# A change to a kernel

A Trainium2 kernel in raw Bass. Each change is traced through the code before it is run; then its result is given, and at the end why.

## The inputs

From the reference program:

~~~python
D_MODEL = 1024
BATCH = 1
SEQ = 1024
DEPTH = 1
DEC_BATCH = 1
DEC_SEQ = 64
PAST_LEN = 512
CHUNK = 64
D_LRU = 512
N_LRU_HEADS = 8
LRU_HEAD_DIM = D_LRU // N_LRU_HEADS
CONV_WIDTH = 4
LRU_C = 8.0
D_S5 = 512
S5_GROUP = 16
N_S5_GROUPS = D_S5 // S5_GROUP
S5_STATE = 64
D_MIX = D_LRU + D_S5
D_IN = 2 * D_LRU + D_S5
PEER_HEADS = 8
PEER_NKEYS = 128
PEER_EXPERTS = PEER_NKEYS * PEER_NKEYS
PEER_DQ = 256
PEER_TOPK = 16
PEER_BLOCK = 256
EPS = 1e-6
kernel_name = "hybrid_rglru_s5_peer_stream_step"
~~~

The reference program's inputs, by name, type and shape:

~~~text
x_prompt: float32 [1, 1024, 1024]
x_sample: float32 [1, 64, 1024]
cache_conv: float32 [1, 1, 3, 512]
state_lru: float32 [1, 1, 512]
state_s5_re: float32 [1, 1, 32, 64]
state_s5_im: float32 [1, 1, 32, 64]
c_prompt: float32 [1, 1024]
c_sample: float32 [1, 1024]
w_ada: float32 [1, 1024, 6144]
b_ada: float32 [1, 6144]
norm1: float32 [1, 1024]
norm2: float32 [1, 1024]
w_in: float32 [1, 1024, 1536]
conv_w: float32 [1, 4, 512]
conv_b: float32 [1, 512]
lru_wa: float32 [1, 8, 64, 64]
lru_ba: float32 [1, 512]
lru_wx: float32 [1, 8, 64, 64]
lru_bx: float32 [1, 512]
lru_lam: float32 [1, 512]
s5_a_re: float32 [1, 32, 64]
s5_a_im: float32 [1, 32, 64]
s5_log_dt: float32 [1, 32]
s5_b_re: float32 [1, 32, 64, 16]
s5_b_im: float32 [1, 32, 64, 16]
s5_c_re: float32 [1, 32, 16, 64]
s5_c_im: float32 [1, 32, 16, 64]
s5_d: float32 [1, 512]
s5_w_glu: float32 [1, 512, 512]
s5_b_glu: float32 [1, 512]
gn_lru: float32 [1, 512]
gn_s5: float32 [1, 512]
w_out: float32 [1, 1024, 1024]
peer_wq: float32 [1, 1024, 2048]
peer_keys: float32 [1, 8, 2, 128, 128]
peer_u: float32 [1, 16384, 1024]
peer_v: float32 [1, 16384, 1024]
norm_f: float32 [1024]
~~~

## The kernel

This version passes the check below. Parts that the changes do not touch are left out, as marked.

~~~python
from contextlib import ExitStack
import concourse.bass as bass
from concourse import mybir
F32 = mybir.dt.float32
F32R = mybir.dt.float32r
U32 = mybir.dt.uint32
ALU = mybir.AluOpType
ACT = mybir.ActivationFunctionType
AX = mybir.AxisListType
P = 128
DM = 1024
DK = DM // P
SEQ, DSEQ = 1024, 64
NT = SEQ + DSEQ
L = 8
NC, NCS = SEQ // L, DSEQ // L
DL = 512
ML = DL // P
DIN = 3 * DL
CW = 4
LRU_C = 8.0
G, GS, SP = 32, 16, 64
PAIRS = G // 2
HEADS, TOPK, NKEYS = 8, 16, 128
NTILE = 9
EPS = 1e-6
SLOTS = NC + 1 + NCS + 1
SFLAT = PAIRS * SLOTS
CHUNKS = [(0, 3, 384), (3, 3, 384), (6, 2, 320)]
NS = 4
NSC = NS * P
ND = NT - NSC
NB = ND // 64
DCHUNKS = [(0, 5, 320), (5, 4, 256)]
NROWS = P * P
STEPS = NS * P // 8
TWO_PI = 6.283185307179586
MAGIC = 12582912.0
NEG = -3.0e38
NLINK = 20
NCAND = 4 * 16 + 12 * 4
PACK = {}
_at = 0
for _n, _w in (("cT", 16), ("norm1", 8), ("norm2", 8), ("conv_w", 16), ("conv_b", 4), ("ba", 4), ("bx", 4),
               ("lam", 4), ("bglu", 4), ("gnl", 4), ("gns", 4), ("h0", 4), ("cache", 12), ("are", 16), ("aim", 16),
               ("ldt", 16), ("s0re", 16), ("s0im", 16), ("bre", 256), ("bim", 256), ("cre", 256), ("cim", 256),
               ("wa", 512), ("wx", 512)):
    PACK[_n] = (_at, _at + _w)
    _at += _w
NPACK = _at
ARENA = 49936
PRM = 49936
W1 = NC + 1 + NCS
NMOD = 32
X0, HT, WZ, WU = 0, 9216, 17920, 26112
WADA = (9216, 13312, 30208, 34304)
OC, K0, XR, TMP1152, JUNK0, BADA = 38400, 17920, 43008, 43008, 44160, 47360
BBW, PWW, PWR, DDG, TMP256 = 48112, 48624, 48912, 49168, 49680
EE, XRTMP, UT_, US_, U8_ = 0, 4416, 30464, 34848, 26112
VV, T1, T2, MD = (4416, 6624), 35360, 43008, 45216
XAP, XAS, XC, GA, TT = 26112, 8832, 0, 43760, 26112
RG, IG, TG, HS, YL = 9216, 13568, 17920, 0, 17920
WGLU, MODB = 22272, (35360, 4416, 6464)
MROW, MROW0, GYT, YS5, SQ = 38400, 17920, 26112, 34848, (9216, 13568)
WOUT, X1, MT, JUNK3 = (4416, 39200), 22272, 31488, 32512
G1B, G2B = 43760, 45808
XN2, H2T = 0, 9216
IALL, PICK, WQ, KEYS, QT, SB, WK = 17920, 21376, 27136, 31232, 33280, 35456, 37760
CAND, CW2, D1, D0 = 38016, 40320, 42624, 44928
TURN = (4608, 5632, 6656, 7680, 23296, 24320, 47232, 48256)
HHI, HLO, RING, UR, UH, YSP, GATE, UVI, HROW = 0, 4608, 9216, 17408, 19456, 21504, 25600, 26112, 27136
PQ, CB, ITR = 9216, 31232, 47616
YB, WR, CBD, VR = 31232, 35840, 40448, 42752
XL, NF, JUNK4, G2L = 0, 17408, 18432, 19456
def trunk(nc, A, O):
    with ExitStack() as ctx:
        def sb(name, shape, dt=F32):
            return ctx.enter_context(nc.sbuf_tensor(name, shape, dt))
        def sem(name):
            return ctx.enter_context(nc.semaphore(name))
        base = nc.sbuf_base
        base += -base % 32
        arena = sb("arena", [P, ARENA + NPACK])
        def placed(name, off, n):
            return nc.alloc_sbuf_tensor_at(name, [P, n], F32, offset=base + 4 * off)
        h2_buf, wq_buf = placed("h2", H2T, 8704), placed("wq", WQ, 4096)
        turn_buf = [placed(f"u_turn{b}", at, 1024) for b, at in enumerate(TURN)]
        u_in_buf, v_in_buf, c_in_buf = placed("u_raw", UR, 2048), placed("v_rows", VR, 8192), placed("c_raw", CBD, 2304)
        w_in_buf, y_sum_buf = placed("w", WR, 4608), placed("y_sum", YB, 4608)
        ring_buf, h_rows, y_rows = placed("ring", RING, 8192), placed("h_rows", HROW, 4096), placed("y_rows", YSP, 4096)
        gates = placed("gates", GATE, 512)
        x1_buf, norm_f_buf = placed("x1", XL, 9216), placed("norm_f", NF, 1024)
        square_buf, g2_buf = placed("square", JUNK4, 1024), placed("g2_row", G2L, 1024)
        def rounded(name, off, n):
            return nc.alloc_sbuf_tensor_at(name, [P, n], F32R, offset=base + 4 * off)
        h_hi, h_lo = rounded("h_hi", HHI, 4608), rounded("h_lo", HLO, 4608)
        u_hi, u_lo = rounded("u_hi", UH, 2048), rounded("u_lo", UR, 2048)
        prm = placed("prm", PRM, NPACK)
        ident = sb("ident", [P, P])
        ones = sb("ones", [P, 1])
        iota = sb("iota", [P, P])
        mcol = sb("mcol", [P, 48, 2])
        csil = sb("csil", [P, 16])
        a1 = sb("a1", [P, DK, 2])
        a2 = sb("a2", [P, DK, 2])
        s5c = sb("s5c", [P, 24, PAIRS])
        ssq = sb("ssq", [P, 4 * NTILE])
        lrc = sb("lrc", [P, 24])
        fin = sb("fin", [P, 72])
        rms3 = sb("rms3", [P, 30])
        rms4 = sb("rms4", [P, 30])
        ps = [ctx.enter_context(nc.psum_tensor(f"ps{i}", [P, 512], F32)) for i in range(8)]
        coef = nc.dram_tensor("coef_dram", (64, P, NB, 2, 64), F32, kind="Internal").ap()
        u_table = nc.dram_tensor("u_table", (NROWS, DM), F32, kind="Internal").ap()
        k0d = nc.dram_tensor("k0_dram", (GS, 4096), F32, kind="Internal").ap()
        yd = nc.dram_tensor("y_dram", (8, GS, 4, L, W1), F32, kind="Internal").ap()
        g2d = nc.dram_tensor("g2_dram", (P, DM), F32, kind="Internal").ap()
        x1d = nc.dram_tensor("x1_dram", (P, 9216), F32, kind="Internal").ap()
        def ar(off, n, parts=P):
            return arena[0:parts, off:off + n]
        def seg(buf, off, n, parts=P):
            return buf[0:parts, off:off + n]
        def par(name, parts=P):
            return prm[0:parts, PACK[name][0]:PACK[name][1]]
        ddg = ar(DDG, DL, GS)
# ... lines 126 to 130 left out
        at = PICK
# ... lines 132 to 141 left out
        def iall(a, n, t0, nt, h):
            v = ar(IALL + 1152 * a + P * t0, P * nt, n).rearrange("p (t j) -> p t j", t=nt)
            return v[:, :, bass.ds(TOPK * h, TOPK)]
        def itc(a, b, n, k):
            return ar(ITR + ND * a, ND)[:, bass.ds(64 * b + n, k)]
# ... lines 147 to 149 left out
        def slot(n):
            return seg(ring_buf, 1024 * n, 1024)
        S = {}
        def s(name):
            if name not in S:
                S[name] = sem(name)
            return S[name]
        plan, where = [], {}
        def jobs(stage, n, who):
            for i in range(n):
                where[stage, i] = len(plan)
                plan.append(who(i) if callable(who) else who)
# ... lines 162 to 185 left out
        def empties(upto, e):
            return sum(p == e for p in plan[:upto])
        def bank_for(pe, stage, i):
            j = where[stage, i]
            if j >= 8:
                pe.wait_ge(emptied[plan[j - 8]], empties(j - 7, plan[j - 8]))
            return ps[j % 8]
        def filled(eng, stage, i):
            j = where[stage, i]
            eng.wait_ge(bank_full, j + 1)
            return ps[j % 8]
        def stage_emptied(eng, stage, n=None):
            upto = where[stage, (n or n_stage[stage]) - 1] + 1
            for e in ("act", "dve"):
                if empties(upto, e):
                    eng.wait_ge(emptied[e], empties(upto, e))
        block = ctx.enter_context(nc.Block())
        def group(q, e):
            return 8 * (q // 2) + 2 * e + q % 2
        def y_groups(q):
            return [2 * n + q // 6 for n in range(3 * (q % 6), min(3 * (q % 6) + 3, PAIRS))]
        ut = ar(UT_, G * W1).rearrange("p (g n) -> p g n", g=G)
        def cols(t):
            return (t * P, P) if t < 8 else (SEQ, DSEQ)
# ... lines 210 to 225 left out
        def _(sp):
            def load(dst, src, name, n=16):
                sp.dma_start(dst, src).then_inc(s(name), n)
            load(prm[:, :], A["pack"], "params_in")
            load(ar(BADA, P, 48), A["b_ada"][0].rearrange("(j p) -> j p", p=P), "b_ada_in")
# ... lines 231 to 256 left out
            def load_mod(n):
                load(ar(MODB[n % 3], 2048).rearrange("p (k n) -> p k n", k=8),
                     wv[:, :, 2048 + 256 * n:2048 + 256 * n + 256], f"w_ada_in{n % 3}")
# ... lines 260 to 264 left out
            for j in range(L):
                load(tv[GS * j:GS * j + GS, :, GS * j:P], kv[:, :, 0:P - GS * j], "toeplitz_in")
            sp.wait_ge(bank_full, where["z", 23] + 1)
            load(ar(WGLU, 2048).rearrange("p (k n) -> p k n", k=4), A["w_glu"].rearrange("(k p) n -> p k n", p=P),
                 "w_glu_in")
            sp.wait_ge(bank_full, where["y", 11] + 1)
            sp.wait_ge(s("fin_ready"), 1)
            load_mod(1)
            load_mod(2)
            for n in range(3, NMOD // 2):
                if n % 2 == 0:
                    sp.wait_ge(bank_full, where["modB", (n - 3) // 2] + 1)
                else:
                    sp.wait_ge(s("mod_done"), (n - 3) // 2 + 1)
                load_mod(n)
            stage_emptied(sp, "y")
            sp.wait_ge(s("fin_ready"), 2)
            sp.dma_start(O["fin"], fin[:, :]).then_inc(s("states_out"), 16)
            stage_emptied(sp, "modT")
            for half in range(2):
                load(ar(WOUT[half], 4096).rearrange("p (k n) -> p k n", k=4),
                     A["w_out"][512 * half:512 * half + 512].rearrange("(k p) n -> p k n", p=P), "w_out_in")
            stage_emptied(sp, "g1")
            sp.dma_start(g2d, ar(G2B, 1024)).then_inc(s("g2_out"), 16)
            sp.wait_ge(s("ys5_ready"), ML)
            load(ar(X1, 8192).rearrange("p (k d) -> p k d", k=8), A["xp"], "x_again_in")
            load(ar(X1 + 8192, 1024, DSEQ), A["xs"], "x_again_in")
            sp.wait_ge(s("g2_out"), 16)
            sp.wait_ge(s("x1_ready"), NTILE)
            sp.dma_start(x1d[:, 0:8192], ar(X1, 8192)).then_inc(s("x1_out"), 16)
            sp.dma_start(x1d[0:DSEQ, 8192:9216], ar(X1 + 8192, 1024, DSEQ)).then_inc(s("x1_out"), 16)
            sp.wait_ge(s("x1_out"), 32)
            stage_emptied(sp, "h2T")
            load(ar(KEYS, 2048), A["keys"], "keys_in")
            for h in range(2):
                load(seg(wq_buf, 2048 * h, 2048), A["wq"][h], f"wq_in{h}")
            for r in range(5):
                load(turn_buf[r][:, :], A["ut"][r], f"ut_in{r}")
            def turn_table(i, first=False, last=False):
                for r in range(32):
                    b = r % 8
                    sp.wait_ge(s("ut_moved"), 64 * i + 2 * r + 2)
                    sp.dma_start(u_table[bass.ds(4096 * i + P * r, P), :], turn_buf[b][:, :]).then_inc(
                        s(f"table_out{b}"), 16)
                    if not (last and r >= 27):
                        b = (r + 5) % 8
                        if not (first and r < 3):
# ... lines 312 to 323 left out
            def store_block(b, buf):
                sp.wait_ge(s("c_moved"), 16 * b + 16)
                sp.dma_start(coef[:, :, bass.ds(b, 1), :, :].rearrange("g p b e n -> p g (b e n)"),
                             ar(CB + 8192 * buf, 8192).rearrange("p (g n) -> p g n", g=64)).then_inc(
                    s(f"coef_out{buf}"), 16)
# ... lines 329 to 339 left out
            def load_u(t, e):
                sp.wait_ge(s("s_bank_full"), 4 * t + 2 * e - 2)
                load(seg(u_in_buf, 1024 * e, 1024), A["ut"][bass.ds(2 * t + e, 1)].rearrange("t p n -> (t p) n"),
                     f"u_in{e}")
            def load_c(t, u):
                load(seg(c_in_buf, 1152 * u, 1152), coef[bass.ds(t, 1)].rearrange("t p b e n -> (t p) (b e n)"),
                     f"c_in{u}")
            def load_v(t, r):
                load(seg(v_in_buf, 2048 * r, 2048), A["vt"][bass.ds(t, 1)].rearrange("t p n -> (t p) n"), f"v_in{r}")
            def load_step(t, r, first=False):
                load_u(t, 0)
                sp.wait_ge(s("w_weighed"), 4 * t - 4)
                load_c(t, r % 2)
                load_u(t, 1)
                if not first:
                    sp.wait_ge(s("v_bank_full"), 8 * t - 8 * (r % 2) - 16)
                load_v(t, r)
# ... lines 357 to 381 left out
        def _(pool):
# ... lines 383 to 396 left out
                def lk(ins):
                    cnt[0] += 1
                    ins.then_inc(s("decode_chain"), 1)
                    pool.wait_ge(s("decode_chain"), 11 * h + cnt[0])
# ... lines 401 to 434 left out
            def u_rest_of(t, e):
                o = 1024 * e
                pool.wait_ge(s(f"u_hi_ready{e}"), t + 1)
                nc.gpsimd.tensor_tensor(u_lo[:, o:o + 1024], seg(u_in_buf, o, 1024),
                                        u_hi[:, o:o + 1024].bitcast(F32), ALU.subtract).then_inc(
                    s(f"u_lo_ready{e}"), 1)
            def u_rest(t):
                for e in range(2):
                    u_rest_of(t, e)
            pool.wait_ge(s("picksT_moved"), 6)
            u_rest(0)
            v_table = A["vt"].rearrange("t p (e d) -> (t p e) d", e=2)
            def gather(n, table, at):
                nc.gpsimd.indirect_dma_start(
                    out=slot(n), out_offset=None, in_=table,
                    in_offset=bass.IndirectOffsetOnAxis(ap=uvi[:, at:at + 1], axis=0)).then_inc(s(f"ring_in{n}"), 16)
            def u_row(g, p):
                if 8 * g + p >= 4:
                    pool.wait_ge(s("u_rows_done"), 8 * g + p - 3)
                gather(2 * (p % 4), u_table, 16 * g + p)
            def v_row(g, p):
                if 8 * g + p >= 4:
                    pool.wait_ge(s("v_rows_done"), 8 * g + p - 3)
                gather(2 * (p % 4) + 1, v_table, 16 * g + 8 + p)
# ... lines 459 to 469 left out
        def _(pe):
            mm = nc.tensor.matmul
            full = lambda ins: ins.then_inc(bank_full, 1)
            pe.wait_ge(s("csil_ready"), 1)
            cs = csil[:, :].rearrange("p (k s) -> p k s", s=2)
# ... lines 475 to 478 left out
            for n in range(4):
# ... lines 480 to 484 left out
                full(last)
            def rows_to_columns(stage, rows_of, at, n_cols):
                stage_emptied(pe, rows_of)
                b = bank_for(pe, stage, 0)
                for n in range(n_cols):
                    last = mm(b[:, 2 * n:2 * n + 2], ar(at + P * n, P, 2), ident[0:2, 0:2], start=True, stop=True)
                full(last)
            rows_to_columns("modA", "mod", MROW0, 16)
            def turn(stage, nd, src, srcs):
                for j in range(nd):
                    for q in range(3):
                        b = bank_for(pe, stage, 3 * j + q)
                        if q < 2:
                            for t in range(4):
                                last = nc.tensor.transpose(b[:, P * t:P * t + P], src(4 * q + t, j), ident[:, :])
                        else:
                            last = nc.tensor.transpose(b[:, 0:DSEQ], srcs(j), ident[0:DSEQ, 0:DSEQ])
                        full(last)
# ... lines 503 to 597 left out
            for q in range(6):
                b = bank_for(pe, "g1", q)
                for n in range(4):
                    j = (16 if q < 4 else 40) + 4 * (q % 2) + n
                    g = q // 2 % 2
                    last = mm(b[:, P * n:P * n + P], mcol[:, j, g:g + 1].to_broadcast([P, P]), ident[:, :],
                              start=True, stop=True)
                full(last)
            pe.wait_ge(s("gy_in"), 16 * 8)
            pe.wait_ge(s("w_glu_in"), 16)
            w = ar(WGLU, 2048).rearrange("p (k n) -> p k n", k=4)
            def token_sums(half):
                for t in range(NTILE):
                    c0, n = cols(t)
                    last = mm(ps[where["rms", 0] % 8][0:n, 9 * half + t:9 * half + t + 1], ar(SQ[half] + c0, n),
                              ones[:, :], start=True, stop=True)
                return last
            for m in range(ML):
                if m == ML - 1:
                    bank_for(pe, "rms", 0)
                    pe.wait_ge(s("sums_ready"), 1)
                    token_sums(0)
                for q, (k0, nk, width) in enumerate(CHUNKS):
                    b = bank_for(pe, "glu", 3 * m + q)
                    for k in range(4):
                        last = mm(b[:, 0:width], w[:, k, P * m:P * m + P], ar(GYT + NT * k + P * k0, width),
                                  start=k == 0, stop=k == 3)
                    full(last)
            pe.wait_ge(s("sums_ready"), 2)
            full(token_sums(1))
            pe.wait_ge(s("halves_scaled"), 2)
            pe.wait_ge(s("w_out_in"), 32)
            w = [ar(at, 4096).rearrange("p (k n) -> p k n", k=4) for at in WOUT]
            for t in range(NTILE):
                c0, n = cols(t)
                for nh in range(2):
                    for half, src in enumerate((YL, YS5)):
                        b = bank_for(pe, "mix", 4 * t + 2 * nh + half)
                        for k in range(4):
                            last = mm(b[0:n, :], ar(src + NT * k + c0, n), w[half][:, k, 512 * nh:512 * nh + 512],
                                      start=k == 0, stop=k == 3)
                        full(last)
            pe.wait_ge(s("xn2_ready"), NTILE)
            turn("h2T", 8, lambda t, j: ar(XN2 + 1024 * t + P * j, P), lambda j: ar(XN2 + 8192 + P * j, P, DSEQ))
            stage_emptied(pe, "h2T")
            h2 = seg(h2_buf, 0, 8704).rearrange("p (k n) -> p k n", k=8)
            pe.wait_ge(s("keys_in"), 16)
            def query(hd, hb, i, c, chunks, first=False):
                w = seg(wq_buf, 2048 * hb + 1024 * c, 1024).rearrange("p (k n) -> p k n", k=8)
                if c == 0 and 0 in chunks:
                    pe.wait_ge(s(f"wq_in{hb}"), 16 * i + 16)
                for q in chunks:
                    k0, nk, width = CHUNKS[q]
                    if not (first and c == 0):
                        pe.wait_ge(s("q_moved"), 3 * (2 * hd + c) + q - 2)
                    for k in range(8):
                        last = mm(ps[q][:, 0:width], w[:, k, :], h2[:, k, P * k0:P * k0 + width],
                                  start=k == 0, stop=k == 7)
                    last.then_inc(s("q_full"), 1)
            def key_scores(hd, c, first=False):
                if c == 0:
                    pe.wait_ge(s("kbuf_ready"), hd + 1)
                pe.wait_ge(s("q_moved"), 3 * (2 * hd + c) + 3)
                if not (first and c == 0):
                    pe.wait_ge(s("s_moved"), 2 * hd + c)
                for t in range(NTILE):
                    c0, n = cols(t)
                    last = mm(ps[3 + t // 4][0:n, P * (t % 4):P * (t % 4) + P], ar(QT + NT * c + c0, n),
                              kbuf[:, c, :], start=True, stop=True)
                last.then_inc(s("s_full"), 1)
            def turn_tiles(hd, rs, first=False):
                for r in rs:
                    pe.wait_ge(s(f"ut_in{r % 8}"), 32 * hd + 16 * (r // 8) + 16)
                    for half in range(2):
                        if not (first and r == 0):
                            pe.wait_ge(s("ut_moved"), 32 * hd + 2 * r + half - 1)
                        for k in range(4):
                            last = nc.tensor.transpose(ps[6 + half][:, P * k:P * k + P],
                                                       seg(turn_buf[r % 8], 512 * half + P * k, P), ident[:, :])
                        last.then_inc(s("ut_full"), 1)
# ... lines 678 to 719 left out
            def coef_block(b, first):
                for g in range(8):
                    pe.wait_ge(s("rows_ready"), 8 * b + g + 1)
                    if g % 2:
                        pe.wait_ge(s("i1_rows_ready"), 4 * b + g // 2 + 1)
                    if not (first and g < 4):
                        pe.wait_ge(s("c_moved"), 16 * b + 2 * g - 6)
                    for j in range(8):
                        bank = ps[2 * (g % 4) + j // 4][:, :].rearrange("p (i n) -> p n i", n=4)
                        last = mm(bank[:, j % 4, :], ar(PQ + 2048 * (g % 4) + P * j, P),
                                  ar(PQ + 2048 * (g % 4) + 1024 + P * j, P), start=True, stop=True)
                    last.then_inc(s("c_full"), 1)
# ... lines 732 to 753 left out
            def values(g, wp, m, first=False):
                d, (c0, nb, width) = m // 2, DCHUNKS[m % 2]
                if not (first and m < 4):
                    pe.wait_ge(s("y_added"), 16 * g + m - 3)
                for n in range(4):
                    r, e = 2 * wp + n // 2, n % 2
                    ow = 2304 * wp + 1152 * (n // 2) + ND * e + 64 * c0
                    last = mm(ps[4 + m % 4][:, 0:width], seg(v_in_buf, 2048 * r + 1024 * e + P * d, P),
                              seg(w_in_buf, ow, width), start=n == 0, stop=n == 3)
                last.then_inc(s("v_bank_full"), 1)
            def turn_step(k, r, first=False):
                wp, u = 1 - r // 2, r % 2
                g = 2 * k + (r // 2 - 1)
                for j in range(4):
                    scores(4 * k + r, j)
                    if u == 0 and j == 0:
                        for n in range(2):
                            pe.wait_ge(s(f"v_in{2 * wp + n}"), 16 * k + 16 * (r // 2))
                        pe.wait_ge(s("w_weighed"), 16 * k + 8 * (r // 2))
                    for m in (8 * u + 2 * j, 8 * u + 2 * j + 1):
                        values(g, wp, m, first)
# ... lines 775 to 799 left out
        def _(act):
            av = nc.scalar.activation
            done = lambda ins: ins.then_inc(emptied["act"], 1)
            act.wait_ge(s("params_in"), 32)
            av(csil[:, :], par("cT"), ACT.Sigmoid).then_inc(s("csig_ready"), 1)
            av(s5c[:, 0, :], par("ldt"), ACT.Exp).then_inc(s("s5_dt_ready"), 1)
            act.wait_ge(s("s5_lrdt_ready"), 1)
            av(s5c[:, 3, :], s5c[:, 1, :], ACT.Exp).then_inc(s("s5_mag_ready"), 1)
# ... lines 808 to 816 left out
            def mod_row(n):
                b = filled(act, "mod", n)
                done(nc.scalar.copy(ar(MROW0 + 512 * n, 512, 2), b[0:2, :]))
            mod_row(0)
            act.wait_ge(s("x_in"), 32)
            for t in range(NTILE):
                n = cols(t)[1]
                if t:
                    act.wait_ge(s("ssq1"), t)
                av(ar(JUNK0, 1024, n), ar(X0 + 1024 * t, 1024, n), ACT.Square, accum_out=ssq[0:n, t:t + 1]).then_inc(
                    s("ssq1"), 1)
            act.wait_ge(s("mean_squares_ready"), 2)
# ... lines 829 to 896 left out
                done(av(ut[:, gs[0]:gs[-1] + 1:2, :], b[:, 0:W1 * len(gs)].rearrange("p (g n) -> p g n", n=W1),
                        ACT.Gelu_apprx_tanh))
            act.wait_ge(emptied["act"], empties(where["y", 11] + 1, "act"))
            for k in range(L):
                act.dma_start(yd.rearrange("m i j k n -> i j m k n")[:, :, :, k],
                              ut[GS * k:GS * k + GS].rearrange("p (j m) n -> p j m n", m=8)).then_inc(s("y_stored"), 16)
            act.wait_ge(s("y_stored"), 16 * L)
            gy = ar(GYT, 4352).rearrange("p (j n) -> p j n", j=4)
            yv = yd.rearrange("m i j k n -> (m i) j k n")
            with nc.allow_non_contiguous_dma(reason="eight columns of each group"):
                for j in range(4):
                    act.dma_start(gy[:, j, 0:SEQ].rearrange("p (k c) -> p k c", k=L), yv[:, j, :, 0:P]).then_inc(
                        s("gy_in"), 16)
                    act.dma_start(gy[:, j, SEQ:NT].rearrange("p (k c) -> p k c", k=L), yv[:, j, :, P + 1:W1]).then_inc(
                        s("gy_in"), 16)
            for q in range(8):
                b = filled(act, "modB", q)
                done(nc.scalar.copy(ar(MROW + 512 * q, 512, 2), b[0:2, :]))
            act.wait_ge(s("yl_ready"), 1)
            for q in range(6):
                b = filled(act, "g1", q)
                done(nc.scalar.copy(ar(G1B + 512 * q if q < 4 else G2B + 512 * (q - 4), 512), b[:, :]))
            av(ar(SQ[0], 4352), ar(YL, 4352), ACT.Square).then_inc(s("sq_ready"), 1)
            def square_of_s5(m):
                act.wait_ge(s("ys5_ready"), m + 1)
                av(ar(SQ[1] + NT * m, NT), ar(YS5 + NT * m, NT), ACT.Square).then_inc(s("sq_ready"), 1)
            for m in range(ML):
                for q, (k0, nk, width) in enumerate(CHUNKS):
                    b = filled(act, "glu", 3 * m + q)
                    done(av(ar(YS5 + NT * m + P * k0, width), b[:, 0:width], ACT.Sigmoid, bias=par("bglu")[:, m:m + 1]))
                if m:
                    square_of_s5(m - 1)
            square_of_s5(ML - 1)
            act.wait_ge(s("mean_squares_ready"), 4)
            av(ssq[:, 0:16], ssq[:, 18:34], ACT.Sqrt).then_inc(s("roots_ready"), 1)
            av(ssq[0:DSEQ, 16:18], ssq[0:DSEQ, 34:36], ACT.Sqrt).then_inc(s("roots_ready"), 1)
            for t in range(NTILE):
                n = cols(t)[1]
                act.wait_ge(s("x1_ready"), t + 1)
                if t:
                    act.wait_ge(s("ssq3"), t)
                else:
                    act.wait_ge(s("ssq1"), NTILE)
                av(ar(JUNK3, 1024, n), ar(X1 + 1024 * t, 1024, n), ACT.Square, accum_out=rms3[0:n, t:t + 1]).then_inc(
                    s("ssq3"), 1)
            act.wait_ge(s("mean_squares_ready"), 6)
            av(rms3[:, 20:28], rms3[:, 10:18], ACT.Sqrt).then_inc(s("roots_ready"), 1)
            av(rms3[0:DSEQ, 28:29], rms3[0:DSEQ, 18:19], ACT.Sqrt).then_inc(s("roots_ready"), 1)
            act.wait_ge(s("a2_ready"), 1)
            modulated(act, "act", "h2T", h2_buf, a2, 24)
            act.wait_ge(s("keys_in"), 16)
            def softmax_exp(h):
                act.wait_ge(s("softmax_in"), h + 1)
                av(smx[:, 0:8, :], smx[:, 0:8, :], ACT.Exp)
                av(smx[0:DSEQ, 8, :], smx[0:DSEQ, 8, :], ACT.Exp).then_inc(s("softmax_exp"), 1)
            def table_moves(h, rs):
                for r in rs:
                    for half in range(2):
                        act.wait_ge(s("ut_full"), 32 * h + 2 * r + half + 1)
                        nc.scalar.copy(seg(turn_buf[r % 8], 512 * half, 512), ps[6 + half][:, :]).then_inc(
                            s("ut_moved"), 1)
# ... lines 958 to 961 left out
                def q_moves(c, qs):
                    for q in qs:
                        act.wait_ge(s("q_full"), 3 * (2 * h + c) + q + 1)
                        width = CHUNKS[q][2]
                        nc.scalar.copy(ar(QT + NT * c + 384 * q, width), ps[q][:, 0:width]).then_inc(s("q_moved"), 1)
                def s_moves(c):
                    act.wait_ge(s("s_full"), 2 * h + c + 1)
                    if not first:
                        act.wait_ge(s("scores_read"), 2 * h + c - 1)
                    for half in range(2):
                        nc.scalar.copy(ar(SB + 1152 * c + 512 * half, 512), ps[3 + half][:, :])
                    nc.scalar.copy(ar(SB + 1152 * c + 1024, P, DSEQ), ps[5][0:DSEQ, 0:P]).then_inc(s("s_moved"), 1)
# ... lines 974 to 1005 left out
            def u_first(t, e):
                act.wait_ge(s(f"u_in{e}"), 16 * t + 16)
                nc.scalar.copy(u_hi[:, 1024 * e:1024 * e + 1024], seg(u_in_buf, 1024 * e, 1024)).then_inc(
                    s(f"u_hi_ready{e}"), 1)
            def first_rows(b, g):
                at = PQ + 2048 * (g % 4)
                for j in range(8):
                    last = av(ar(at + P * j, P), iota[:, :], ACT.Square, scale=-1.0, bias=itc(0, b, 8 * g + j, 1))
                last.then_inc(s("i1_squares_ready"), 1)
                act.wait_ge(s("i1_squares_ready"), 4 * b + g // 2 + 1)
                rows = ar(at, 1024)
                av(rows, rows, ACT.Relu, scale=-1.0, bias=ones[:, :]).then_inc(s("i1_rows_ready"), 1)
# ... lines 1018 to 1064 left out
            def square_of(t):
                n = cols(t)[1]
                act.wait_ge(s("x2_done"), t + 1)
                if t:
                    act.wait_ge(s("ssq4"), t)
                else:
                    act.wait_ge(s("ssq3"), NTILE)
                av(seg(square_buf, 0, 1024, n), seg(x1_buf, 1024 * t, 1024, n), ACT.Square,
                   accum_out=rms4[0:n, t:t + 1]).then_inc(s("ssq4"), 1)
# ... lines 1074 to 1090 left out
        def _(dve):
            V = nc.vector
            chain = [0]
            def link(ins):
                chain[0] += 1
                ins.then_inc(s("dve_chain"), 1)
                dve.wait_ge(s("dve_chain"), chain[0])
            def tt(o, a, b, op):
                return V.tensor_tensor(o, a, b, op)
            def ts(o, a, x, y, op0, op1=None):
                return V.tensor_scalar(o, a, x, y, op0, op1) if op1 is not None else V.tensor_scalar(o, a, x, None, op0)
            done = lambda ins: ins.then_inc(emptied["dve"], 1)
            C = lambda i: s5c[:, i, :]
            dve.wait_ge(s("csig_ready"), 1)
            tt(csil[:, :], csil[:, :], par("cT"), ALU.mult).then_inc(s("csil_ready"), 1)
            dve.wait_ge(s("s5_dt_ready"), 1)
            tt(C(1), C(0), par("are"), ALU.mult).then_inc(s("s5_lrdt_ready"), 1)
            link(tt(C(2), C(0), par("aim"), ALU.mult))
            link(ts(lrc[:, 16:20], par("lam"), -1.0, None, ALU.mult))
            tt(lrc[:, 0:4], par("lam"), lrc[:, 16:20], ALU.max).then_inc(s("lam_abs_ready"), 1)
            dve.wait_ge(s("lam_exp_ready"), 1)
            ts(lrc[:, 8:12], lrc[:, 4:8], 1.0, None, ALU.add).then_inc(s("lam_w_ready"), 1)
            dve.wait_ge(s("lam_w_ready"), 1)
            link(ts(lrc[:, 20:24], lrc[:, 8:12], 1.0, None, ALU.is_equal))
# ... lines 1115 to 1123 left out
            link(ts(lrc[:, 20:24], lrc[:, 12:16], LRU_C / 2, None, ALU.mult))
            ts(lrc[:, 16:20], lrc[:, 12:16], -LRU_C, None, ALU.mult).then_inc(s("lam_ready"), 1)
            for f in range(2):
                ph, t = C(7 + 4 * f), C(5)
# ... lines 1128 to 1157 left out
            def b3(v, shape):
                return v.unsqueeze(2).to_broadcast(shape)
            def cmul(o_re, o_im, a_re, a_im, b_re, b_im, t1, neg=False, flag=None):
                tt(o_re, a_re, b_re, ALU.mult)
                link(tt(t1, a_im, b_im, ALU.mult))
# ... lines 1163 to 1188 left out
            for k in range(L):
                link(V.tensor_copy(pwr[:, :, :, k], pw[:, :, :, L - 1 - k]))
            def rnorm(src, mid, root, n8, ns, width, nth):
                ts(mid[:, 0:n8], src[:, 0:n8], 1.0 / width, EPS, ALU.mult, ALU.add).then_inc(s("mean_squares_ready"), 1)
                ts(mid[0:DSEQ, n8:n8 + ns], src[0:DSEQ, n8:n8 + ns], 1.0 / width, EPS, ALU.mult, ALU.add).then_inc(
                    s("mean_squares_ready"), 1)
                dve.wait_ge(s("roots_ready"), 2 * nth)
                link(V.reciprocal(root[:, 0:n8], root[:, 0:n8]))
                link(V.reciprocal(root[0:DSEQ, n8:n8 + ns], root[0:DSEQ, n8:n8 + ns]))
# ... lines 1198 to 1215 left out
            for t in range(NTILE):
                n = cols(t)[1]
                x = ar(X0 + 1024 * t, 1024, n)
                ts(x, x, ssq[0:n, 18 + t:19 + t], None, ALU.mult).then_inc(s("xn_ready"), 1)
            def mod_columns(stage, j0, nj):
                b = filled(dve, stage, 0)
                m = mcol[:, j0:j0 + nj, :]
                dve.wait_ge(emptied["dve"], empties(where[stage, 0], "dve"))
                done(tt(m, b[:, 0:2 * nj].rearrange("p (j s) -> p j s", s=2), m, ALU.add))
                dve.wait_ge(emptied["dve"], empties(where[stage, 0] + 1, "dve"))
            def one_plus(dst, sc0, norm, name):
                link(ts(dst[:, :, :], mcol[:, sc0:sc0 + 8, :], 1.0, None, ALU.add))
                tt(dst[:, :, :], dst[:, :, :], par(norm).unsqueeze(2).to_broadcast([P, 8, 2]), ALU.mult).then_inc(
                    s(name), 1)
            mod_columns("modA", 0, 16)
# ... lines 1231 to 1234 left out
            E = [ar(EE + SFLAT * r, SFLAT).rearrange("p (a n) -> p a n", a=PAIRS) for r in range(2)]
# ... lines 1236 to 1256 left out
            for m in range(ML):
                V.memset(ar(XAP + 1027 * m, 3), 0.0).then_inc(s("xa_clear"), 1)
                V.tensor_copy(ar(XAS + 67 * m, 3), par("cache")[:, 3 * m:3 * m + 3]).then_inc(s("xa_clear"), 1)
            stage_emptied(dve, "v")
            for r, name in enumerate(("s0re", "s0im")):
# ... lines 1262 to 1307 left out
            for m in range(ML):
# ... lines 1309 to 1311 left out
                                            op0=ALU.add, op1=ALU.mult))
                link(tt(ar(IG + o, NT), ar(IG + o, NT), ar(TG + o, NT), ALU.mult))
                V.tensor_tensor_scan(ar(HS + o, SEQ), ar(RG + o, SEQ), ar(IG + o, SEQ), 0.0, ALU.mult, ALU.add)
                link(V.tensor_tensor_scan(ar(HS + o + SEQ, DSEQ), ar(RG + o + SEQ, DSEQ), ar(IG + o + SEQ, DSEQ),
                                          par("h0")[:, m:m + 1], ALU.mult, ALU.add))
                V.tensor_copy(fin[:, 64 + m:65 + m], ar(HS + o + SEQ - 1, 1))
                last = V.tensor_copy(fin[:, 68 + m:69 + m], ar(HS + o + NT - 1, 1))
                if m == ML - 1:
                    last.then_inc(s("fin_ready"), 1)
                tk = lambda off, n: ar(off, n).rearrange("p (c k) -> p k c", k=L)
                ct = lambda off, n: ar(off, n).rearrange("p (k c) -> p k c", k=L)
                tt(ct(YL + o, SEQ), tk(HS + o, SEQ), tk(GA + o, SEQ), ALU.mult)
                last = tt(ct(YL + o + SEQ, DSEQ), tk(HS + o + SEQ, DSEQ), tk(GA + o + SEQ, DSEQ), ALU.mult)
            last.then_inc(s("yl_ready"), 1)
            dve.wait_ge(s("yl_ready"), 1)
            mod_columns("modT", 16, NMOD)
            one_plus(a2, 32, "norm2", "a2_ready")
            def summed(half, m):
                total = ar(SQ[half], NT)
                add = tt(total, total, ar(SQ[half] + NT * m, NT), ALU.add)
                if m < ML - 1:
                    link(add)
                else:
                    add.then_inc(s("sums_ready"), 1)
            def scaled(src, name, m):
                x = ar(src + NT * m, NT)
                return ts(x, x, par(name)[:, m:m + 1], None, ALU.mult)
            dve.wait_ge(s("sq_ready"), 1)
            for m in range(1, ML):
                summed(0, m)
            for m in range(ML):
                last = scaled(YL, "gnl", m)
            last.then_inc(s("halves_scaled"), 1)
            dve.wait_ge(s("gy_in"), 16 * 8)
            for m in range(ML + 1):
                if m < ML:
                    stage_emptied(dve, "glu", 3 * m + 3)
                    y = ar(YS5 + NT * m, NT)
                    tt(y, y, ar(GYT + NT * m, NT), ALU.mult).then_inc(s("ys5_ready"), 1)
                if m:
                    dve.wait_ge(s("sq_ready"), m + 1)
                    if m > 1:
                        summed(1, m - 1)
                    last = scaled(YS5, "gns", m - 1)
            last.then_inc(s("halves_scaled"), 1)
            b = filled(dve, "rms", 0)
            for half in range(2):
                V.tensor_copy(ssq[:, 8 * half:8 * half + 8], b[:, 9 * half:9 * half + 8])
                last = V.tensor_copy(ssq[0:DSEQ, 16 + half:17 + half], b[0:DSEQ, 9 * half + 8:9 * half + 9])
# ... lines 1361 to 1365 left out
            for t in range(NTILE):
                n, g = cols(t)[1], t // 8
                for nh in range(2):
                    m0, m1 = ar(MT + 512 * nh, 512, n), ar(X1 + 1024 * t + 512 * nh, 512, n)
                    rl = ssq[0:n, t:t + 1] if t < 8 else ssq[0:n, 16:17]
                    rs = ssq[0:n, 8 + t:9 + t] if t < 8 else ssq[0:n, 17:18]
                    b = filled(dve, "mix", 4 * t + 2 * nh)
                    done(ts(m0, b[0:n, :], rl, None, ALU.mult))
                    dve.wait_ge(emptied["dve"], empties(where["mix", 4 * t + 2 * nh] + 1, "dve"))
                    b = filled(dve, "mix", 4 * t + 2 * nh + 1)
                    done(V.scalar_tensor_tensor(out=m0, in0=b[0:n, :], scalar=rs, in1=m0, op0=ALU.mult, op1=ALU.add))
                    dve.wait_ge(emptied["dve"], empties(where["mix", 4 * t + 2 * nh + 1] + 1, "dve"))
                    link(tt(m0, m0, ar(G1B + 1024 * g + 512 * nh, 512, n), ALU.mult))
                    last = tt(m1, m1, m0, ALU.add)
# ... lines 1380 to 1384 left out
            for t in range(NTILE):
                n = cols(t)[1]
                ts(ar(XN2 + 1024 * t, 1024, n), ar(X1 + 1024 * t, 1024, n), rms3[0:n, 20 + t:21 + t], None,
                   ALU.mult).then_inc(s("xn2_ready"), 1)
            dve.wait_ge(s("a2_ready"), 1)
            modulated(dve, "dve", "h2T", h2_buf, a2, 24)
            stage_emptied(dve, "h2T")
# ... lines 1392 to 1394 left out
                def lk(ins):
                    cnt[0] += 1
                    ins.then_inc(s("pick_chain"), 1)
                    dve.wait_ge(s("pick_chain"), NLINK * h + cnt[0])
# ... lines 1399 to 1513 left out
            tt(h_lo[:, :].rearrange("p (k n) -> p k n", k=8),
               seg(h2_buf, 0, 8704).rearrange("p (k n) -> p k n", k=8)[:, :, NSC:NT],
               h_hi[:, :].rearrange("p (k n) -> p k n", k=8).bitcast(F32), ALU.subtract).then_inc(s("h_split"), 1)
            dve.wait_ge(s("h_split"), 2)
            dve.wait_ge(s("picksT_moved"), 6)
# ... lines 1519 to 1543 left out
            def dot(g, u, p):
                dve.wait_ge(s(f"ring_in{2 * (p % 4)}"), 32 * g + 16 * (p // 4) + 16)
                row = slot(2 * (p % 4))
                V.scalar_tensor_tensor(out=row, in0=row, scalar=1.0, in1=h_rows[:, bass.ds(1024 * tile_of[0], 1024)],
                                       op0=ALU.mult, op1=ALU.mult, accum_out=dots[:, u, p:p + 1]).then_inc(
                    s("u_rows_done"), 1)
            def weights_of(g, u):
                dve.wait_ge(s("acts_ready"), g + 1)
                tt(acts[:, u, :], acts[:, u, :], gates[:, bass.ds(8 * g, 8)], ALU.mult).then_inc(s("pick_weights"), 1)
                dve.wait_ge(s("pick_weights"), g + 1)
            def add_row(g, u, p, first=False):
                dve.wait_ge(s(f"ring_in{2 * (p % 4) + 1}"), 32 * g + 16 * (p // 4) + 16)
                if not (first and p == 0):
                    dve.wait_ge(s("v_rows_done"), 8 * g + p)
                y = y_rows[:, bass.ds(1024 * tile_of[1], 1024)]
                V.scalar_tensor_tensor(out=y, in0=slot(2 * (p % 4) + 1), scalar=acts[:, u, p:p + 1], in1=y,
                                       op0=ALU.mult, op1=ALU.add).then_inc(s("v_rows_done"), 1)
            def add_up(t, m, first=False):
                c0, nb, width = DCHUNKS[m % 2]
                dve.wait_ge(s("v_bank_full"), 16 * t + m + 1)
                if not first:
                    dve.wait_ge(s("y_added"), 16 * t + m - 15)
                y = seg(y_sum_buf, ND * (m // 2) + 64 * c0, width)
                tt(y, ps[4 + m % 4][:, 0:width], y, ALU.add).then_inc(s("y_added"), 1)
            def u_rest(t, e):
                o = 1024 * e
                dve.wait_ge(s(f"u_hi_ready{e}"), t + 1)
                tt(u_lo[:, o:o + 1024], seg(u_in_buf, o, 1024), u_hi[:, o:o + 1024].bitcast(F32),
                   ALU.subtract).then_inc(s(f"u_lo_ready{e}"), 1)
            def dve_step(k, r, first=False, early=False, last=False):
                t, u = 4 * k + r, r % 2
# ... lines 1575 to 1612 left out
            def sparse_sum(t):
                dve.wait_ge(s("v_rows_done"), P * (t + 1))
                y = seg(y_rows, 1024 * t, 1024)
                link(tt(y, y, g2_buf[:, :], ALU.mult))
                x = seg(x1_buf, 1024 * t, 1024)
                tt(x, y, x, ALU.add).then_inc(s("x2_done"), 1)
            def scaled_out(t):
                n = cols(t)[1]
                x = seg(x1_buf, 1024 * t, 1024, n)
                V.scalar_tensor_tensor(out=x, in0=x, scalar=rms4[0:n, 20 + t:21 + t], in1=seg(norm_f_buf, 0, 1024, n),
                                       op0=ALU.mult, op1=ALU.mult).then_inc(s("y_ready"), 1)
# ... lines 1624 to 1662 left out
_ROWS = {"pack": (P, NPACK), "b_ada": (2, 6 * DM), "ddiag": (GS, DL), "w_ada": (DM, 6 * DM), "xp": (P, L, DM),
         "xs": (DSEQ, DM), "w_in": (DM, DIN), "w_glu": (DL, DL), "w_out": (DM, DM), "keys": (P, 2048),
         "wq": (HEADS, P, 2048), "ut": (P, P, DM), "vt": (64, P, 2048), "norm_f": (P, DM)}
_OUTS = {"yp": (P, L, DM), "ys": (DSEQ, DM), "conv_p": (P, ML, 3), "conv_s": (P, ML, 3), "fin": (P, 72)}
def kernel(**inputs):
# ... lines 1668 to 1671 left out
    def chan(a):
        return a.reshape(a.shape[0], -1, P).transpose(2, 1, 0)
    def pairs(a):
        a = a.reshape((PAIRS, 2, SP) + a.shape[2:])
        return np.moveaxis(a, 0, 2).reshape((P, PAIRS) + a.shape[3:])
    def heads(a):
        out = np.zeros((P, ML, P), a.dtype)
        for h in range(8):
            o = 64 * (h % 2)
            out[o:o + 64, h // 2, o:o + 64] = a[h]
        return out
# ... lines 1683 to 1694 left out
    data = {
        "pack": np.concatenate([cols[n].reshape(P, -1) for n in PACK], axis=1),
        "b_ada": np.broadcast_to(v["b_ada"], (2, 6 * DM)),
        "ddiag": np.broadcast_to(v["s5_d"], (GS, DL)),
        "w_ada": v["w_ada"][0],
        "xp": v["x_prompt"][0].reshape(P, L, DM),
# ... lines 1701 to 1710 left out
    for name, shape in _ROWS.items():
        arrays[f"in_{name}"] = np.ascontiguousarray(data[name])
        assert arrays[f"in_{name}"].shape == shape, (name, arrays[f"in_{name}"].shape)
        A[name] = nc.dram_tensor(f"in_{name}", shape, F32, kind="ExternalInput").ap()
    for name, shape in _OUTS.items():
        O[name] = nc.dram_tensor(f"out_{name}", shape, F32, kind="ExternalOutput").ap()
# ... lines 1717 to 1722 left out
    def s5(o):
        return f[:, o:o + 16].reshape(2, SP, PAIRS).transpose(2, 0, 1).reshape(1, 1, G, SP)
# ... lines 1725 to 1728 left out
~~~

## The check

Each version is built for the chip and then run in the instruction-level simulator with its race detector on. The run must end, and the outputs must be finite and agree with the reference within bounds. A version can fail by a data race, a semaphore race, a deadlock, NaN or inf, wrong values, a read of memory that it has not written, or a refusal by the build. The simulator fills memory that was never written with NaN and refuses most reads of bytes that still belong to an earlier tile.

## Change 1, to the kernel above

~~~diff
--- before.py
+++ after.py
@@ -61,7 +61,8 @@
 XAP, XAS, XC, GA, TT = 26112, 8832, 0, 43760, 26112
 RG, IG, TG, HS, YL = 9216, 13568, 17920, 0, 17920
 WGLU, MODB = 22272, (35360, 4416, 6464)
-MROW, MROW0, GYT, YS5, SQ = 38400, 17920, 26112, 34848, (9216, 13568)
+MROW, MROW0, GYT, YS5, SQ = 38400, 17920, 26112, 34848, (30464, 13568)
+YLH, WOH = 9216, 0
 WOUT, X1, MT, JUNK3 = (4416, 39200), 22272, 31488, 32512
 G1B, G2B = 43760, 45808
 XN2, H2T = 0, 9216
@@ -95,6 +96,9 @@
             return nc.alloc_sbuf_tensor_at(name, [P, n], F32R, offset=base + 4 * off)
         h_hi, h_lo = rounded("h_hi", HHI, 4608), rounded("h_lo", HLO, 4608)
         u_hi, u_lo = rounded("u_hi", UH, 2048), rounded("u_lo", UR, 2048)
+        yl_hi, yl_lo = rounded("yl_hi", YLH, 4352), rounded("yl_lo", YL, 4352)
+        yl_buf, wo_buf = placed("yl", YL, 4352), placed("w_out0", WOUT[0], 4096)
+        wo_hi, wo_lo = rounded("wo_hi", WOH, 4096), rounded("wo_lo", WOUT[0], 4096)
         prm = placed("prm", PRM, NPACK)
         ident = sb("ident", [P, P])
         ones = sb("ones", [P, 1])
@@ -282,7 +286,7 @@
             sp.dma_start(O["fin"], fin[:, :]).then_inc(s("states_out"), 16)
             stage_emptied(sp, "modT")
             for half in range(2):
-                load(ar(WOUT[half], 4096).rearrange("p (k n) -> p k n", k=4),
+                load((ar(WOUT[1], 4096) if half else wo_buf[:, :]).rearrange("p (k n) -> p k n", k=4),
                      A["w_out"][512 * half:512 * half + 512].rearrange("(k p) n -> p k n", p=P), "w_out_in")
             stage_emptied(sp, "g1")
             sp.dma_start(g2d, ar(G2B, 1024)).then_inc(s("g2_out"), 16)
@@ -627,16 +631,25 @@
             full(token_sums(1))
             pe.wait_ge(s("halves_scaled"), 2)
             pe.wait_ge(s("w_out_in"), 32)
-            w = [ar(at, 4096).rearrange("p (k n) -> p k n", k=4) for at in WOUT]
+            pe.wait_ge(s("yl_split"), 2)
+            pe.wait_ge(s("wo_split"), 2)
+            w = ar(WOUT[1], 4096).rearrange("p (k n) -> p k n", k=4)
+            w_parts = [v[:, :].rearrange("p (k n) -> p k n", k=4) for v in (wo_hi, wo_lo)]
+            y_parts = [v[:, :].rearrange("p (k n) -> p k n", k=4) for v in (yl_hi, yl_lo)]
             for t in range(NTILE):
                 c0, n = cols(t)
                 for nh in range(2):
-                    for half, src in enumerate((YL, YS5)):
-                        b = bank_for(pe, "mix", 4 * t + 2 * nh + half)
-                        for k in range(4):
-                            last = mm(b[0:n, :], ar(src + NT * k + c0, n), w[half][:, k, 512 * nh:512 * nh + 512],
-                                      start=k == 0, stop=k == 3)
-                        full(last)
+                    e = slice(512 * nh, 512 * nh + 512)
+                    b = bank_for(pe, "mix", 4 * t + 2 * nh)
+                    for k in range(4):
+                        for i, (y, o) in enumerate(((0, 0), (0, 1), (1, 0))):
+                            last = mm(b[0:n, :], y_parts[y][:, k, c0:c0 + n], w_parts[o][:, k, e],
+                                      start=k == 0 and i == 0, stop=k == 3 and i == 2)
+                    full(last)
+                    b = bank_for(pe, "mix", 4 * t + 2 * nh + 1)
+                    for k in range(4):
+                        last = mm(b[0:n, :], ar(YS5 + NT * k + c0, n), w[:, k, e], start=k == 0, stop=k == 3)
+                    full(last)
             pe.wait_ge(s("xn2_ready"), NTILE)
             turn("h2T", 8, lambda t, j: ar(XN2 + 1024 * t + P * j, P), lambda j: ar(XN2 + 8192 + P * j, P, DSEQ))
             stage_emptied(pe, "h2T")
@@ -909,14 +922,14 @@
                         s("gy_in"), 16)
                     act.dma_start(gy[:, j, SEQ:NT].rearrange("p (k c) -> p k c", k=L), yv[:, j, :, P + 1:W1]).then_inc(
                         s("gy_in"), 16)
+            act.wait_ge(s("yl_ready"), 1)
+            av(ar(SQ[0], 4352), ar(YL, 4352), ACT.Square).then_inc(s("sq_ready"), 1)
             for q in range(8):
                 b = filled(act, "modB", q)
                 done(nc.scalar.copy(ar(MROW + 512 * q, 512, 2), b[0:2, :]))
-            act.wait_ge(s("yl_ready"), 1)
             for q in range(6):
                 b = filled(act, "g1", q)
                 done(nc.scalar.copy(ar(G1B + 512 * q if q < 4 else G2B + 512 * (q - 4), 512), b[:, :]))
-            av(ar(SQ[0], 4352), ar(YL, 4352), ACT.Square).then_inc(s("sq_ready"), 1)
             def square_of_s5(m):
                 act.wait_ge(s("ys5_ready"), m + 1)
                 av(ar(SQ[1] + NT * m, NT), ar(YS5 + NT * m, NT), ACT.Square).then_inc(s("sq_ready"), 1)
@@ -1324,8 +1337,6 @@
                 last = tt(ct(YL + o + SEQ, DSEQ), tk(HS + o + SEQ, DSEQ), tk(GA + o + SEQ, DSEQ), ALU.mult)
             last.then_inc(s("yl_ready"), 1)
             dve.wait_ge(s("yl_ready"), 1)
-            mod_columns("modT", 16, NMOD)
-            one_plus(a2, 32, "norm2", "a2_ready")
             def summed(half, m):
                 total = ar(SQ[half], NT)
                 add = tt(total, total, ar(SQ[half] + NT * m, NT), ALU.add)
@@ -1340,8 +1351,18 @@
             for m in range(1, ML):
                 summed(0, m)
             for m in range(ML):
-                last = scaled(YL, "gnl", m)
+                last = ts(seg(yl_buf, NT * m, NT), ar(YL + NT * m, NT), par("gnl")[:, m:m + 1], None, ALU.mult)
             last.then_inc(s("halves_scaled"), 1)
+            dve.wait_ge(s("halves_scaled"), 1)
+            V.tensor_copy(yl_hi[:, :], yl_buf[:, :]).then_inc(s("yl_split"), 1)
+            dve.wait_ge(s("yl_split"), 1)
+            tt(yl_lo[:, :], yl_buf[:, :], yl_hi[:, :].bitcast(F32), ALU.subtract).then_inc(s("yl_split"), 1)
+            mod_columns("modT", 16, NMOD)
+            one_plus(a2, 32, "norm2", "a2_ready")
+            dve.wait_ge(s("w_out_in"), 32)
+            V.tensor_copy(wo_hi[:, :], wo_buf[:, :]).then_inc(s("wo_split"), 1)
+            dve.wait_ge(s("wo_split"), 1)
+            tt(wo_lo[:, :], wo_buf[:, :], wo_hi[:, :].bitcast(F32), ALU.subtract).then_inc(s("wo_split"), 1)
             dve.wait_ge(s("gy_in"), 16 * 8)
             for m in range(ML + 1):
                 if m < ML:
~~~

### Trace

1. The diff, in order.
   - `SQ[0]` moves from 9216 to 30464. New offsets are `YLH = 9216` and `WOH = 0`.
   - Six aliases appear: `yl_hi`, `yl_lo` and `yl_buf` (4352 words each), and `wo_buf`, `wo_hi` and `wo_lo` (4096 words each).
   - The half-0 `w_out` load goes through `wo_buf`; half 1 stays on `arena`.
   - PE waits on `yl_split` and `wo_split`. The even `mix` banks take 12 F32R matmuls and the odd ones keep 4 F32 matmuls.
   - ACT waits for `yl_ready` and squares YL before the `modB` and `g1` copies.
   - DVE moves `mod_columns("modT")` and `one_plus` behind the YL scaling and split, then splits `w_out`.

2. Word ranges. `SQ[0]` is 30464..34816, `YLH` 9216..13568, `YL` 17920..22272, `WOH` 0..4096, `WOUT[0]` 4416..8512 and `SQ[1]` 13568..17920. `YS5` is 34848..39200, `GYT` 26112..30464, `X1` 22272..31488, `MT` 31488..32512 and `JUNK3` 32512..33536. The new `SQ[0]` therefore shares words with `UT_` (30464..34848), the `X1` tail, `MT` and `JUNK3`. The aliases add no space, since they lie inside the arena.

3. Does the early Square overwrite `ut` while the stores to `yd` still read it? ACT issues 8 stores and then runs `act.wait_ge(s("y_stored"), 16 * L)`, which is 128 = 8 × 16, so every store has landed. PE's reads of `ut` for stage y end before bank y 11 is full, and ACT has emptied that bank. DVE work that precedes `yl_ready` is ordered by `act.wait_ge(s("yl_ready"), 1)`. The Square starts on dead bytes.

4. Does the second `x_again_in` load, on words 30464..31488, overtake `token_sums(0)`?
   - It waits for `ys5_ready` of 4. The fourth increment is the DVE multiply for m = 3, behind `stage_emptied(dve, "glu", 12)`.
   - ACT empties glu 9..11 after PE fills them, and PE issued `token_sums(0)` before those matmuls.
   - The Trainium skill's TensorE page says MATMULs start and complete in program order, so the sums have read 30464..31552 by then.
   - The squares and the DVE sums come earlier through `sq_ready` and DVE's own queue.
   - `MT` is written by DVE only after a `mix` bank fills, and `JUNK3` only after `x1_ready`. The chain covers all three.

5. Is YL still unscaled when it is squared? DVE runs `dve.wait_ge(s("sq_ready"), 1)` before `summed` and before the scaling. ACT's first `sq_ready` is the Square of YL; the next ones need `ys5_ready`, which comes later on DVE. One increment can meet that wait, so the norm sums keep their meaning.

6. The YL split. For m = 0..3, `ts(seg(yl_buf, NT * m, NT), ar(YL + NT * m, NT), ...)` reads `arena` words and writes the same words as `yl_buf`. Four times 1088 is 4352, so all of `yl_buf` is written under that name before it is read. The last op increments `halves_scaled` to 1 and DVE waits for it, so the copy sees finished data on the in-order queue. `yl_hi` increments `yl_split` to 1, and DVE waits before reading it. The subtraction writes over `yl_buf` in place with equal element positions, as `u_lo` does over `u_in_buf`. `YLH` covers old RG words, whose scans ended before `yl_ready`.

7. The `w_out` split. DVE waits `w_out_in` ≥ 32, which takes both 16-count DMAs, so no partial count can pass. `wo_buf` was written by its own load. `wo_hi` at 0..4096 covers `HS`, last read by DVE before `yl_ready`. `wo_lo` is in place, behind `wo_split` ≥ 1. The DMA into 4416..8512 replaces `MODB[1]` and `MODB[2]`, and still follows `stage_emptied(sp, "modT")`.

8. Is there a wait cycle from the moved blocks?
   - ACT at `yl_ready` needs DVE's scans and gates. The printed DVE lines from the scan loop to `yl_ready` wait on nothing from `modB`.
   - PE may stall on `modB` banks until ACT resumes, and ACT resumes after one Square.
   - DVE's wait for `sq_ready` needs only that Square.
   - `modT` needs `modB` emptied by ACT, which does not need DVE in between. `modT` then releases SP's load, and PE's `g1` reads of `mcol`.
   - DVE's wait for `w_out_in` comes after its own `modT` emptying. PE can run `g1` and glu meanwhile, since ACT empties both.
   - PE's `sums_ready` of 1 comes before DVE blocks on `modT`.
   
   Every edge points backward. Some PE lines around `modB` and `modT` are left out.

9. Removed and moved waits. ACT's `yl_ready` now comes earlier in its queue, so the `G1B` copies over `GA` (43760) remain behind it. `MROW` copies (38400..42496) move later and still precede `modT` by `emptied`. DVE keeps one `modT` emptying, so the numbers in `empties(...)` agree with the plan. `mod_columns` still waits before and after.

10. PE operands. Both sides of each of the 12 products are F32R, and every such tensor was written as F32R by a DVE op, the form `u_lo` and `h_lo` already use. k = 0, i = 0 carries `start`; k = 3, i = 2 carries `stop`. Width is 512, one bank; n is 128, or 64 for the last tile. A product is hi·hi + hi·lo + lo·hi, so only lo·lo is lost. Banks remain `4t+2nh` and `4t+2nh+1`, with t = 8, nh = 1 giving 34 and 35, so 36 fills match DVE's `filled` calls. The Trainium skill does not say that F32R forbids 64 stationary columns.

11. Is F32R data overwritten before PE ends? `X1` stops at 31488 and starts at 22272, clear of YL and YLH. `XN2` (0..9216) covers `wo_hi` and `wo_lo`, but DVE writes it after emptying the last `mix` bank and after the roots. `h2_buf` covers `yl_hi` later still, behind `xn2_ready` and the transposes. The region is free when reused.

12. Names and scope. PE's `e` is a slice only in the mix loop; `values` and the other printed helpers bind their own `e`, `w` and `r`. `scaled` and `summed` still exist where used. Whether a tensor name such as "yl" repeats in unseen lines cannot be settled.

13. Weighing. No fault was found. The riskiest new access is the `SQ[0]` block under the `X1` tail, closed by `sp.wait_ge(s("ys5_ready"), ML)` through glu 9..11. What remains is the build's acceptance of the 64-column F32R operand. The forecast is that the version passes.

Verdict before the run: it passes the check (chance of passing: 83 in 100).

### Result

The version passed the check. It also gave the right result on a Trainium2 chip.

## Why change 1 passed

A near version read memory that it had not written, or went out of bounds:

~~~text
RuntimeError: Attempt to read data for sbuf tensor yl_78 (id: 36) accessed memory that's potentially conflicting with
  - arena (line 79, 
~~~

From that version to this one:

~~~diff
--- before.py
+++ after.py
@@ -287,5 +287,5 @@
             stage_emptied(sp, "modT")
             for half in range(2):
-                load(ar(WOUT[half], 4096).rearrange("p (k n) -> p k n", k=4),
+                load((ar(WOUT[1], 4096) if half else wo_buf[:, :]).rearrange("p (k n) -> p k n", k=4),
                      A["w_out"][512 * half:512 * half + 512].rearrange("(k p) n -> p k n", p=P), "w_out_in")
             stage_emptied(sp, "g1")
@@ -1352,5 +1352,5 @@
                 summed(0, m)
             for m in range(ML):
-                last = scaled(YL, "gnl", m)
+                last = ts(seg(yl_buf, NT * m, NT), ar(YL + NT * m, NT), par("gnl")[:, m:m + 1], None, ALU.mult)
             last.then_inc(s("halves_scaled"), 1)
             dve.wait_ge(s("halves_scaled"), 1)
~~~

The bytes at 17920 and 4416 carry more than one name: `arena`, the F32 aliases `yl_buf` and `wo_buf`, and the F32R aliases `yl_lo` and `wo_lo`. The place most easily broken is the first read through an alias. The rule comes from the message: a read through `yl` is refused while the bytes were last written under `arena`.

In this version `last = ts(seg(yl_buf, NT * m, NT), ar(YL + NT * m, NT), ...)` reads `arena` and writes the same words as `yl_buf`. Four trips of 1088 words cover all 4352, so `V.tensor_copy(yl_hi[:, :], yl_buf[:, :])` reads bytes owned by `yl`. Likewise the half-0 load writes `wo_buf[:, :]` before `V.tensor_copy(wo_hi[:, :], wo_buf[:, :])`.

The near version used `scaled(YL, "gnl", m)`, which writes through `ar(...)`. The next read through `yl_buf` then met bytes belonging to `arena`, which is the message's "sbuf tensor yl_78 ... conflicting with - arena". Its load through `ar(WOUT[half], 4096)` would likely have met the same refusal at `wo_buf`; that was not run, as the run stopped first at `yl`.

The order in time is held separately: `halves_scaled` ≥ 1 before the copy, `w_out_in` ≥ 32 before the `w_out` split.

The trace in hindsight. The forecast was right. Step 6 decided it ("all of `yl_buf` is written under that name before it is read"), with step 7 for `wo_buf`.

Step 10 holds at "every such tensor was written as F32R by a DVE op, the form `u_lo` and `h_lo` already use": the printed DVE lines write both that way, and Pool also writes `u_lo`, in `u_rest_of`. The four new tensors are DVE-written, so the conclusion stands.

Recounted: 12 products per even bank, 36 `mix` fills, 128 = 8 × 16, `SQ[0]` ending at 34816.

The pass settles for the check the doubts left in steps 10, 12 and 13: the 64-column F32R operand and a repeated name. Step 8 rested partly on left-out PE lines. Its "PE can run `g1` and glu meanwhile, since ACT empties both" says too much: after glu 5 ACT waits for `ys5_ready` in `square_of_s5(0)`, which needs DVE past its `w_out_in` wait. That load depends on `modT` and on no glu bank, so there is still no cycle.

To carry over. When a raw Bass change adds a second tensor name over arena bytes, check that every byte read through the new name was last written through that name, by compute or by DMA, as well as that a wait orders the two.
